# A change to a kernel

A Trainium2 kernel in raw Bass. Each change is traced through the code before it is run; then its result is given, and at the end why.

## The inputs

From the reference program:

~~~python
D_MODEL = 1024
BATCH = 1
SEQ = 256
DEPTH = 2
CHUNK = 64
N_META = 16
N_MIXERS = 2
EPS = 1e-6
GLA_HEADS = 4
GLA_KEY = D_MODEL // 2
GLA_DK = GLA_KEY // GLA_HEADS
GLA_DV = D_MODEL // GLA_HEADS
GLA_GATE_RANK = 16
GLA_TAU = 16.0
GLA_IN = 2 * GLA_KEY + 2 * D_MODEL
ATT_HEADS = 8
ATT_HEAD_DIM = D_MODEL // ATT_HEADS
KV_LATENT = 256
IDX_HEADS = 8
IDX_DIM = 64
TOPK_MAX = 256
Q_BLOCK = 128
DSA_IN = ATT_HEADS * ATT_HEAD_DIM + KV_LATENT + IDX_HEADS * IDX_DIM + IDX_DIM + IDX_HEADS
REL_BUCKETS = 32
REL_MAX_DIST = 128
D_FF = -(-(8 * D_MODEL) // (3 * 256)) * 256
N_GLA = (DEPTH + 1) // 2
N_DSA = DEPTH // 2
PAD = Q_BLOCK - N_META
N_A_LAYERS = DEPTH // 2
N_B_LAYERS = DEPTH - N_A_LAYERS
RMS_EPS = 1e-6
GN_EPS = 1e-5
ROPE_THETA = 10000.0
MASK_VALUE = -1e30
RET_HEADS = 4
RET_QK_DIM = D_MODEL // RET_HEADS
RET_V_DIM = 2 * D_MODEL // RET_HEADS
RET_IN = 2 * RET_HEADS * RET_QK_DIM + 2 * RET_HEADS * RET_V_DIM
MLA_HEADS = 8
MLA_NOPE = 128
MLA_ROPE = 64
def setup_inputs(seed=0):
    out = dict(first_inputs(seed))
    for name, value in second_inputs(seed + 1).items():
        if name != "x":
            out[name + "_2"] = value
    return out
def setup_inputs(seed=0):
    import zlib
    import numpy as np
    out = dict(_drawn_inputs(seed))
    spreads = {}
    factors = {'dsa_g_kv': 3.716,
     'norm_mix_g_2': 4.569,
     'norm_ffn_g_2': 4.986,
     'ret_gn_g_2': 8.0,
     'mla_norm_kv_g_2': 8.0,
     'mla_kv_a_norm_g_2': 8.0,
     'mla_q_a_norm_g_2': 8.0,
     'final_g_2': 2.783}
    for name, (base, spread) in spreads.items():
        noise = np.random.default_rng([zlib.crc32(name.encode()), seed]).standard_normal(out[name].shape)
        drawn = base * np.exp(spread * noise) if base else spread * noise
        out[name] = __import__('jax').numpy.asarray(drawn.astype(out[name].dtype))
    for name, factor in factors.items():
        out[name] = (out[name] * factor).astype(out[name].dtype)
    return out
~~~

## The kernel

This version passes the check below. Parts that the changes do not touch are left out, as marked.

~~~python
from contextlib import ExitStack
import numpy as np
import concourse.bass as bass
from concourse import mybir
F32 = mybir.dt.float32
F32R = mybir.dt.float32r
ALU = mybir.AluOpType
ACT = mybir.ActivationFunctionType
AX = mybir.AxisListType.X
P = 128
T = 272
NM = 16
TQ = 256
D = 1024
# ... lines 15 to 18 left out
NKEY = (144, 272)
MASKED = (80, 208)
# ... lines 21 to 26 left out
BIG = 1.0e30
# ... lines 28 to 44 left out
    def wait_ge(self, sem, v):
        if v > self.top.get(sem.name, 0):
            self.top[sem.name] = v
            self.e.wait_ge(sem, v)
# ... lines 49 to 51 left out
        self.at, self.by, self.value, self.filled = {}, [], [], {}
# ... lines 53 to 58 left out
        self.at[key] = n
# ... lines 60 to 62 left out
    def bank(self, key):
        return self.banks[self.at[key] % 4]
    def full(self, key):
        return self.s_full, self.filled[key]
    def emptied(self, key):
        n = self.at[key]
        return self.sems[self.by[n]], self.value[n]
# ... lines 70 to 76 left out
        self.pair, self.hi, self.lo = pair, pair[:, 0], pair[:, 1]
        self.s_hi, self.s_lo, self.base = s_hi, s_lo, base
def build(nc, A, out):
    ctx = ExitStack()
    with ctx:
# ... lines 82 to 96 left out
        eps6, eps5, one, spare = (small[:, i:i + 1] for i in range(4))
# ... lines 98 to 145 left out
        NE = sum(NKEY)
# ... lines 147 to 188 left out
        m_stat = ar(4, 16)
        KEYS = (slice(0, NKEY[0]), slice(NKEY[0], NE))
        HIDDEN = [slice(KEYS[b].start + MASKED[b], KEYS[b].start + MASKED[b] + 64) for b in range(2)]
# ... lines 192 to 244 left out
        def qrope_slab(W, h0):
            def part(r, j):
                return r[:, j * 384:(j + 1) * 384].rearrange("p (k n) -> p k n", k=6)
            def unit(r, half):
                v = r[:, 0:1536].rearrange("p (a k n) -> p a k n", a=4, k=6)
                return v[:, :, :, 32 * half:32 * half + 32]
            slabs.append(([(lambda r, j=j: part(r, j),
                            W[:, (h0 + j) * 192 + 128:(h0 + j + 1) * 192].rearrange("(k p) n -> p k n", p=P))
                           for j in range(4)],
                          [(lambda r, half=half: unit(r, half), "heads") for half in range(2)]))
        def ffn_slabs(w1, w3, w2):
            for j in range(FC // 2):
                wslab(w1, 0, 8, 256 * j)
                wslab(w3, 0, 8, 256 * j)
            for j in range(4):
                for k0, kc in ((0, 8), (8, 8), (16, 6)):
                    wslab(w2, k0, kc, 256 * j)
        gw = A["gla_w_in"][0]
        gate_slab(A["gla_w_a1"][0])
        for c0 in (512, 768, 0, 256, 1024, 1280, 1536, 1792, 2048, 2304, 2560, 2816):
            wslab(gw, 0, 8, c0)
        for j in range(4):
            wslab(A["gla_w_out"][0], 0, 8, 256 * j)
        fw = A["ffn_w_in"]
        ffn_slabs(fw[0][:, 0:FF], fw[0][:, FF:2 * FF], A["ffn_w_out"][0])
        dw = A["dsa_w_in"][0]
        kidx_slab(dw)
        for c0 in (1024, 1280, 1536):
            wslab(dw, 0, 8, c0)
        head_slab(A["dsa_w_uk"][0])
        head_slab(A["dsa_w_uv"][0])
        for j in range(4):
            wslab(dw, 0, 8, 256 * j)
        for j in range(4):
            row_slab(A["dsa_w_out"][0], 2 * j)
        ffn_slabs(fw[1][:, 0:FF], fw[1][:, FF:2 * FF], A["ffn_w_out"][1])
        rw = A["ret_w_in_2"][0]
        for j in range(4):
            for c0 in (1024 + 256 * j, 256 * j, 2048 + 512 * j, 2304 + 512 * j):
                wslab(rw, 0, 8, c0)
        for j in range(8):
            wslab(rw, 0, 8, 4096 + 256 * j)
        for j in range(4):
            wslab(A["ret_w_o_2"][0], 0, 8, 256 * j)
            wslab(A["ret_w_o_2"][0], 8, 8, 256 * j)
        f1, f3, f2 = A["ffn_w1_2"], A["ffn_w3_2"], A["ffn_w2_2"]
        ffn_slabs(f1[0], f3[0], f2[0])
        wa = A["mla_w_kv_a_2"]
        qa = A["mla_w_q_a_2"][0]
        wslab(qa, 0, 8, 0)
        wslab(wa, 0, 8, 0)
        wslab(wa, 0, 8, 256)
        krope_slab(wa)
        wslab(qa, 0, 8, 256)
# ... lines 299 to 307 stand in the diff
        ffn_slabs(f1[1], f3[1], f2[1])
        units, slab_end, raw_full, filled = [], [], [], [0] * NRAW
        for s, (loads, made) in enumerate(slabs):
            filled[s % NRAW] += 16 * len(loads)
            raw_full.append(filled[s % NRAW])
            for view, kc in made:
                units.append((s, view, kc))
            slab_end.append(len(units) - 1)
        NU = len(units)
        def unit_n(u):
            kc = units[u][2]
            return 8 if kc == "pad" else 6 if kc == "heads" else kc
        def unit_hi(u):
            n = unit_n(u)
            return uh[u % NFIRST][:, 0:n * P].rearrange("p (k n) -> p k n", k=n)
        def unit_lo(u):
            n = unit_n(u)
            return ul[u % NUNIT][:, 0:n * P].rearrange("p (k n) -> p k n", k=n)
        def pieces(u):
            s, view, kc = units[u]
            src = view(raw[s % NRAW])
            if kc == "pad":
                return [(src, slice(0, src.shape[2]))]
            if kc == "heads":
                return [(src[:, g], slice(32 * g, 32 * g + 32)) for g in range(4)]
            return [(src, slice(0, P))]
        PADS = [u for u in range(NU) if units[u][2] == "pad"]
        s_mm, s_ax = sem("s_mm"), sem("s_ax")
        s_dyl, s_myl, s_dout, s_mout = sem("s_dyl"), sem("s_myl"), sem("s_dout"), sem("s_mout")
        lin = Banks(psum[0:4], s_mm, {"D": sem("s_lin_dve"), "A": sem("s_lin_act"), "do": s_dout, "mo": s_mout})
        aux = Banks(psum[4:8], s_ax, {"D": sem("s_aux_dve"), "A": sem("s_aux_act"), "d": s_dyl, "m": s_myl})
        s_raw = [sem(f"s_raw{i}") for i in range(NRAW)]
        s_hi, s_lo, s_pad = sem("s_hi"), sem("s_lo"), sem("s_pad")
        s_const, s_id, s_tab, s_row0, s_row, s_meta, s_mz, s_tsq, s_tr, s_diag, s_a2 = (
            sem(n) for n in ("s_const", "s_id", "s_tab", "s_row0", "s_row", "s_meta", "s_mz", "s_tsq", "s_tr", "s_diag",
                             "s_a2"))
        s_x = [sem(f"s_x{i}") for i in range(2)]
        s_gx = sem("s_gx")
        s_xh, s_xl, s_sq, s_ssq = ([sem(f"{n}{i}") for i in range(9)] for n in ("s_xh", "s_xl", "s_sq", "s_ssq"))
        s_rbc = sem("s_rbc")
        s_silu, s_prod, s_fh, s_fl, s_gsum, s_half = (
            sem(n) for n in ("s_silu", "s_prod", "s_fh", "s_fl", "s_gsum", "s_half"))
        s_gz, s_gv0, s_gact, s_gdve, s_gkd, s_gsq, s_ginv, s_gO, s_gsilu, s_gmul, s_gyh, s_gyl = (
            sem(n) for n in ("s_gz", "s_gv0", "s_gact", "s_gdve", "s_gkd", "s_gsq", "s_ginv", "s_gO", "s_gsilu",
                             "s_gmul", "s_gyh", "s_gyl"))
        (s_dhot, s_dzero, s_bd, s_bias, s_dki, s_dcs, s_dinv, s_dc, s_dch, s_dcl, s_acc, s_best, s_mask,
         s_bm, s_dmax, s_dexp, s_drc, s_dp, s_dyh) = (
            sem(n) for n in ("s_dhot", "s_dzero", "s_bd", "s_bias", "s_dki", "s_dcs", "s_dinv", "s_dc", "s_dch", "s_dcl",
                             "s_acc", "s_best", "s_mask", "s_bm", "s_dmax", "s_dexp", "s_drc", "s_dp", "s_dyh"))
# ... lines 357 to 362 left out
        (s_mzero, s_xkh, s_xkl, s_mcs, s_kr, s_km, s_ckss, s_ckinv, s_ckn, s_xch, s_xcl, s_cqss, s_cqinv, s_cqn, s_xqh,
         s_xql, s_qr, s_mmax, s_mrc, s_mp, s_myh) = (
            sem(n) for n in ("s_mzero", "s_xkh", "s_xkl", "s_mcs", "s_kr", "s_km", "s_ckss", "s_ckinv", "s_ckn", "s_xch",
                             "s_xcl", "s_cqss", "s_cqinv", "s_cqn", "s_xqh", "s_xql", "s_qr", "s_mmax", "s_mrc", "s_mp", "s_myh"))
        s_hg, s_fac, s_out, s_qs = (sem(n) for n in ("s_hg", "s_fac", "s_out", "s_qs"))
# ... lines 368 to 378 left out
        x_cq = Split(aa[:, :, 12:18, :], s_xqh, s_xql)
# ... lines 380 to 382 left out
        def _(e):
# ... lines 384 to 407 left out
            def chunk(key, by, x, n0, n1, k0=0, part=None, pair=False):
                ps = lin.take(w, key, by)
                product(ps, x, n0, n1, k0, True, True, part, pair)
                lin.filled[key] = n_mm
# ... lines 412 to 475 left out
            def ffn(f, n0, between):
# ... lines 477 to 479 left out
                for j in range(FC // 2):
                    for c in range(4):
                        key = (f, "gu"[c // 2], 2 * j + c % 2)
                        if j or c >= 2:
                            chunk(key, "D", x, n0, T, 0, None, f in PAIRED)
# ... lines 485 to 537 left out
            chunk("a1", "D", x, 0, T)
            chunk(("gk", 0), "D", x, 0, T)
# ... lines 540 to 545 left out
            chunk(("gk", 1), "D", x, 0, T)
            gate(0)
            gate(1)
            chunk(("gk", 2), "D", x, 0, T)
            gate(2)
            gate(3)
            chunk(("gk", 3), "D", x, 0, T)
            for c in range(4):
                chunk(("gq", c), "D", x, 0, T)
            for s in range(16):
                chunk(("gv", s) if s < 8 else ("gr", s - 8), "D", x, 0, T)
# ... lines 557 to 576 left out
            def index_head(hd):
# ... lines 578 to 581 left out
                for b in range(2):
                    i = e.matmul(ps[:, KEYS[b]], d_qi[:, c, b * P:(b + 1) * P], d_kim[:, m, 0:NKEY[b]], start=True,
# ... lines 584 to 587 left out
            def dsa_logits(hd):
                w.wait_ge(*lin.emptied(("dq", hd)))
                ps = small(("dL", hd), "D")
                for b in range(2):
                    i = e.matmul(ps[:, KEYS[b]], d_q[hd % 3][:, b * P:(b + 1) * P], d_KT[:, hd, 0:NKEY[b]], start=True,
                                 stop=True)
                done(i, ("dL", hd))
            def weights_turned(stage, hd, E, s_p):
                Eb = [E[:, KEYS[b]] for b in range(2)]
# ... lines 597 to 615 left out
            chunk(("dc", 1), "D", x, 0, T)
# ... lines 617 to 621 left out
            for c in range(4):
                chunk(("di", c), "D", x, NM, T)
# ... lines 624 to 628 left out
            for hd in range(8):
                chunk(("dK", hd), "A", x_c, 0, T, 0, range(2 * (hd % 4), 2 * (hd % 4) + 2))
# ... lines 631 to 634 left out
            for hd in range(8):
                chunk(("dv", hd), "A", x_c, 0, T, 0, range(2 * (hd % 4), 2 * (hd % 4) + 2))
                if hd >= 1:
                    dsa_v(hd - 1)
            for t in range(13):
                if t < 8:
                    chunk(("dq", t), "D", x, NM, T)
# ... lines 642 to 704 left out
                done(e.matmul(ps[:, 0:T], ones[:, :], ssq[1][:, :], start=True, stop=True), "both")
                total(("n", 4), "A", s_ssq[4], 13, ssq[0], TQ)
            for s in range(32):
                hd, r = s // 8, s % 8
                key = ("rkq", hd, r) if r < 4 else ("rv", 4 * hd + r - 4)
                if s == 0:
                    together([key, ("rkq", 0, 1)], x, 0, T, both_totals)
                elif s > 1:
                    chunk(key, "D", x, 0, T)
                if r >= 5:
                    ret_v(4 * hd + r - 5)
                if r == 0 and hd > 0:
                    ret_v(4 * hd - 1)
                ret_after(s)
            for c in range(16):
                chunk(("rg", c), "D", x, 0, T)
                if c == 0:
                    ret_v(15)
                ret_after(32 + c)
            wide("r", y_ret, 0, 2)
            ffn(2, 0, lambda t: None)
            x = norm_x(6)
            def mla_v(c):
                to_tokens(("mv", c), tmp[4 + c % 2], *lin.emptied(("mv", c)))
            def mla_logits(hd):
                w.wait_ge(*lin.emptied(("mn", hd)))
                w.wait_ge(*lin.emptied(("mK", hd)))
                w.wait_ge(s_qr, hd // 4 + 1)
                w.wait_ge(s_qs, 4 * (hd // 4) + 4)
                w.wait_ge(s_km, 4)
                ps = small(("mL", hd), "A")
                for b in range(2):
                    n = NKEY[b]
                    blk = slice(b * P, (b + 1) * P)
                    e.matmul(ps[:, KEYS[b]], m_q[hd % 3][:, blk], m_KT[:, hd, 0:n], start=True, stop=False)
                    i = e.matmul(ps[:, KEYS[b]], m_qr[:, hd // 2, blk], m_km[:, hd % 2, 0:n], start=False, stop=True)
                done(i, ("mL", hd))
            together([("ma", 0), ("ma", 1)], x, NM, T, lambda: total(("n", 6), "A", s_ssq[6], 13, ssq[0], T))
            for c in range(4):
                chunk(("mc", c), "D", x_k, 0, T)
            chunk("mkr", "D", x_k, 0, T)
            for c in range(2, 6):
                chunk(("ma", c), "D", x, NM, T)
                if c == 3:
                    total("mct", "A", s_ckss, 7, ssq[1], T)
            for hd in range(8):
                chunk(("mK", hd), "A", x_ck, 0, T)
                if hd >= 1:
                    mla_v(hd - 1)
# ... lines 754 to 765 stand in the diff
                    rows("m", y_mla, [t - 8])
                if 0 <= t - 4 < 8:
                    attended("m", t - 4, m_vt, m_pt[(t - 4) % 2])
                if 0 <= t - 3 < 8:
                    weights_turned("m", t - 3, m_E[(t - 3) % 4], s_mp)
                if 0 <= t - 1 < 8:
                    mla_logits(t - 1)
            rows("m", y_mla, [5, 6, 7])
            outs = {}
            def turn(k):
                for b in range(2):
                    n = 2 * (k // 4) + b
                    key = ("res", n)
                    if n not in outs:
                        outs[n] = small(key, "AD"[n // 2])
                    w.wait_ge(s_hg, k + 1)
                    i = e.transpose(outs[n][:, (k % 4) * P:(k % 4) * P + P], e_hg[:, k, b * P:(b + 1) * P], ident)
                    if k % 4 == 3:
                        done(i, key)
            x = norm_x(7)
            together([(3, "g", 0), (3, "g", 1)], x, NM, T, lambda: total(("n", 7), "A", s_ssq[7], 13, ssq[0], TQ), True)
            for j in range(FC // 2):
                for c in range(4):
                    if j or c >= 2:
                        chunk((3, "gu"[c // 2], 2 * j + c % 2), "D", x, NM, T, 0, None, True)
            y = ffn_y(3)
            for j in range(4):
                for p in range(3):
                    for c in range(2):
                        key = (3, "o", 2 * j + c)
                        ps = lin.take(w, key, "D") if p == 0 else lin.bank(key)
                        product(ps, y, NM, T, 8 * p, p == 0, p == 2, None, j < 3)
                        lin.filled[key] = n_mm
                        if p == 2 and 2 * j + c >= 2:
                            turn(2 * j + c - 2)
            turn(6)
            turn(7)
            ps = lin.take(w, "fac", "A")
            w.wait_ge(s_ssq[8], 13)
            for b in range(2):
                i = e.matmul(ps[:, b:b + 1], ssq[0][:, b * P:(b + 1) * P], ones[:, 0:1], start=True, stop=True)
            i.then_inc(s_mm, 1)
            n_mm += 1
            lin.filled["fac"] = n_mm
        @block.scalar
        def _(e):
            w = Seen(e)
            u = 0
            def hi():
                nonlocal u
                if u == NU:
                    return
                s = units[u][0]
                w.wait_ge(s_raw[s % NRAW], raw_full[s])
                if u >= NFIRST:
                    w.wait_ge(s_mm, unit_end[u - NFIRST])
                if u in PADS:
                    w.wait_ge(s_pad, 2 * PADS.index(u) + 2)
                for a, cols in pieces(u):
                    i = e.activation(unit_hi(u)[:, :, cols], a, ACT.Copy)
                i.then_inc(s_hi, 1)
                u += 1
# ... lines 828 to 1072 left out
            for t in range(14):
# ... lines 1074 to 1082 left out
                if 0 <= hd < 8:
                    for b in range(2):
                        Eb = d_E[hd % 5][:, KEYS[b]]
# ... lines 1086 to 1159 left out
                    ret_v(14 + c)
                ret_after(31 + c)
                if c >= 1:
                    ret_y_hi(c - 1)
                w.wait_ge(*lin.emptied(("rg", c)))
                if c >= 2:
                    w.wait_ge(s_rmul, c - 1)
                e.activation(r_kept[c % 2], tmp[1 + c % 3][:, :], ACT.Silu).then_inc(s_rsilu, 1)
            ret_y_hi(15)
            wide("r", 2, 5, 0, lambda k: G(gcol["norm_ffn_g_2"] + k))
            ffn(2, 0, lambda t: None)
            wide(2, 3, 6, NM, lambda k: G(gcol["norm_mix_g_2"] + 8 + k))
            def mla_v(c):
                to_tokens(("mv", c), m_vt[:, :, c * P:(c + 1) * P], s_mzero, 2)
            hi()
            w.wait_ge(*lin.full((2, "o", KC - 1)))
            for k in range(KC):
                w.wait_ge(*lin.emptied((2, "o", k)))
                e.activation(ah[:, k, :], h[:, k, :], ACT.Copy, scale=G(gcol["mla_norm_kv_g_2"] + k)).then_inc(s_xkh, 1)
            hi()
            root(("n", 6), float(D), eps6, rbc[:, :])
            for c in range(4):
                hi()
            hi()
            for c in range(2, 6):
                hi()
                if c == 4:
                    root("mct", 512.0, eps6, rst[0][:, :])
                if c == 5:
                    for k in range(4):
                        w.wait_ge(s_ckn, k + 1)
                        e.activation(ah[:, 8 + k, :], m_ck[:, k, :], ACT.Copy).then_inc(s_xch, 1)
            for hd in range(8):
                hi()
                if hd == 4:
                    root("mqt", 768.0, eps6, rst[1][:, 0:TQ])
                    table(ACT.Exp)
                if hd == 5:
                    for k in range(6):
                        w.wait_ge(s_cqn, k + 1)
                        e.activation(ah[:, 12 + k, NM:T], m_cq[:, k, :], ACT.Copy).then_inc(s_xqh, 1)
                key = ("mK", hd)
                w.wait_ge(*lin.full(key))
                e.activation(m_KT[:, hd, :], lin.bank(key)[:, 0:T], ACT.Copy).then_inc(lin.empties(key, "A"), 1)
                hi()
                if hd >= 1:
                    mla_v(hd - 1)
                key = ("mv", hd)
                w.wait_ge(*lin.full(key))
# ... lines 1209 to 1219 stand in the diff
                    weights_turned("m", t - 4, m_pt[(t - 4) % 2])
                if 0 <= t - 5 < 8:
                    y_hi("m", t - 5, s_myh)
                hd = t - 2
                if 0 <= hd < 8:
                    key = ("mL", hd)
                    w.wait_ge(s_mmax, 5 * hd + 5)
                    if hd >= 4:
                        w.wait_ge(*aux.full(("mP", hd - 4, 1)))
                    for b in range(2):
                        i = e.activation(m_E[hd % 4][:, KEYS[b]], aux.bank(key)[:, KEYS[b]], ACT.Exp,
# ... lines 1231 to 1236 stand in the diff
                    if t >= 3:
                        w.wait_ge(*aux.full(("mL", t - 3)))
                    e.activation(m_q[t % 3], lin.bank(key)[:, 0:TQ], ACT.Copy).then_inc(lin.empties(key, "A"), 1)
            rows_h(s_mout, 7, lambda k: G(gcol["norm_ffn_g_2"] + 8 + k))
            ffn(3, NM, lambda t: None)
            table(ACT.Sqrt)
            for j in range(4):
                for p in range(3):
                    for c in range(2):
                        hi()
                        if p == 2:
                            k = 2 * j + c
                            w.wait_ge(*lin.emptied((3, "o", k)))
                            e.activation(e_hg[:, k, :], h[:, k, NM:T], ACT.Copy, scale=G(gcol["final_g_2"] + k)).then_inc(
                                s_hg, 1)
            w.wait_ge(*lin.full("fac"))
            e.activation(e_fac, lin.bank("fac")[:, 0:2], ACT.Sqrt, bias=eps6[:, :], scale=1.0 / D).then_inc(
                lin.empties("fac", "A"), 1)
            for b in range(2):
                key = ("res", b)
                w.wait_ge(s_fac, 1)
                w.wait_ge(*aux.full(key))
                e.activation(e_res[:, b, :], aux.bank(key)[:, :], ACT.Copy, scale=e_fac[:, b:b + 1]).then_inc(
                    aux.empties(key, "A"), 1)
        @block.vector
        def _(e):
            w = Seen(e)
            u = 0
            n_acc = n_best = 0
            def lo():
                nonlocal u
                if u == NU:
                    return
                w.wait_ge(s_hi, u + 1)
                if u >= NUNIT:
                    w.wait_ge(s_mm, unit_end[u - NUNIT])
                for a, cols in pieces(u):
                    i = e.tensor_tensor(unit_lo(u)[:, :, cols], a, unit_hi(u)[:, :, cols].bitcast(F32), ALU.subtract)
                i.then_inc(s_lo, 1)
                u += 1
            def x_lo(i, k, n0, g):
                w.wait_ge(s_xh[i], k + 1)
                e.scalar_tensor_tensor(xl[:, k, n0:T], h[:, k, n0:T], g, xh[:, k, n0:T].bitcast(F32), ALU.mult,
                                       ALU.subtract).then_inc(s_xl[i], 1)
            def scaled(key, dst, n0=0):
                w.wait_ge(*lin.full(key))
                e.tensor_tensor(dst, lin.bank(key)[:, 0:T - n0], rbc[:, n0:T], ALU.mult).then_inc(lin.empties(key, "D"), 1)
            def inverse(i, n0):
                w.wait_ge(*aux.emptied(("n", i)))
                e.reciprocal(rbc[:, n0:T], rbc[:, n0:T]).then_inc(s_rbc, 1)
                w.wait_ge(s_rbc, i)
            def add_h(stage, k, n0):
                key = (stage, "o", k)
                w.wait_ge(*lin.full(key))
                if stage in PAIRED:
                    ps, t, at = lin.bank(key), tmp[4 + k % 2][:, 0:TQ], 14 * PAIRED.index(stage) + 2 * k
                    if k < 6:
                        e.tensor_reduce(t, ps.rearrange("p (a n) -> p n a", a=2), AX, ALU.add).then_inc(s_half, 1)
# ... lines 1295 to 1300 left out
                    e.tensor_tensor(h[:, k, NM:T], h[:, k, NM:T], t, ALU.add).then_inc(lin.empties(key, "D"), 1)
# ... lines 1302 to 1346 left out
            def ffn(f, n0, between):
                n = T - n0
                def sums(key, t):
                    w.wait_ge(*lin.full(key))
                    e.tensor_reduce(t, lin.bank(key).rearrange("p (a n) -> p n a", a=2), AX, ALU.add).then_inc(
# ... lines 1352 to 1409 left out
            e.reciprocal(token, token).then_inc(s_tr, 1)
# ... lines 1411 to 1430 left out
                        e.tensor_copy(S[:, 0, :], ps[:, 0:256]).then_inc(aux.empties(key, "D"), 1)
# ... lines 1432 to 1436 left out
            def gla_normed(c):
                w.wait_ge(*aux.emptied(("gt", c)))
                r = rst[c % 2][:, :]
                e.reciprocal(r, r).then_inc(s_ginv, 1)
# ... lines 1441 to 1524 left out
            def index_head(hd):
                nonlocal n_acc
                w.wait_ge(*aux.emptied(("dI", hd)))
                for b in range(2):
                    t, acc = d_relu[hd % 3][:, KEYS[b]], d_acc[:, KEYS[b]]
# ... lines 1530 to 1536 left out
            def best_eight(k):
                for b in range(2):
                    w.wait_ge(s_best, 4 * k + 1 + b)
                    e.max(d_best[:, b, :], d_acc[:, KEYS[b]]).then_inc(s_best, 1)
                for b in range(2):
                    cur = d_acc[:, KEYS[b]]
# ... lines 1543 to 1569 left out
            for c in range(4):
# ... lines 1571 to 1578 left out
                if c == 2:
                    w.wait_ge(*aux.emptied("dct"))
                    e.reciprocal(rst[0][:, :], rst[0][:, :]).then_inc(s_dinv, 1)
# ... lines 1582 to 1598 left out
            for b in range(2):
                w.wait_ge(s_acc, 15 + b)
                e.memset(d_acc[0:64, HIDDEN[b]], OUT_OF_REACH).then_inc(s_best, 1)
# ... lines 1602 to 1606 left out
            for t in range(14):
# ... lines 1608 to 1612 left out
                if t == 1:
                    w.wait_ge(s_best, 34)
                    e.tensor_scalar(d_acc, d_acc, -2.5e38, -BIG, ALU.is_ge, ALU.mult).then_inc(s_mask, 1)
                hd = t - 4
                if 0 <= hd < 8:
                    w.wait_ge(s_dexp, 2 * hd + 2)
                    e.reciprocal(d_stat[:, 3, 2 * hd:2 * hd + 2], d_stat[:, 2, 2 * hd:2 * hd + 2]).then_inc(s_drc, 1)
# ... lines 1620 to 1624 left out
                if 0 <= hd < 8:
# ... lines 1626 to 1631 left out
                    e.tensor_tensor(E, aux.bank(key)[:, 0:NE], d_bias[:, hd, :], ALU.add).then_inc(aux.empties(key, "D"), 1)
                    w.wait_ge(*aux.emptied(key))
                    for b in range(2):
                        e.tensor_reduce(d_stat[:, 0, 2 * hd + b:2 * hd + b + 1], E[:, KEYS[b]], AX, ALU.max).then_inc(
# ... lines 1636 to 1682 left out
                e.tensor_tensor(tmp[last][:, 0:n], p1, s1, ALU.mult).then_inc(lin.empties(k1, "D"), 1)
                e.tensor_tensor(tmp[last + 1][:, 0:n], p2, c1, ALU.mult).then_inc(lin.empties(k2, "D"), 1)
# ... lines 1685 to 1689 left out
            def ret_after(s):
# ... lines 1691 to 1710 left out
                if 0 <= hd < 4 and r == 3:
                    root = rst[(hd + 1) % 2][:, :]
                    w.wait_ge(*aux.emptied(("rr", hd)))
                    e.reciprocal(root, root).then_inc(s_rinv, 1)
# ... lines 1715 to 1724 left out
            for s in range(32):
# ... lines 1726 to 1735 left out
                    e.tensor_tensor(rq, rq, ps[:, NM:T], ALU.add).then_inc(aux.empties("both", "D"), 1)
                if s == 2:
                    w.wait_ge(s_rms, 1)
                    e.reciprocal(rbc[:, :], rbc[:, :]).then_inc(s_rbc, 1)
# ... lines 1740 to 1744 left out
                if s == 7:
                    w.wait_ge(*aux.emptied(("n", 4)))
                    e.reciprocal(r4, r4).then_inc(s_jr, 1)
# ... lines 1748 to 1783 left out
            scaled(("ma", 0), m_cq[:, 0, :], NM)
            scaled(("ma", 1), m_cq[:, 1, :], NM)
            e.tensor_tensor(m_cs, cst[:, C_COSM:C_COSM + T], rbc[:, :], ALU.mult).then_inc(s_mcs, 1)
            e.tensor_tensor(m_sn, cst[:, C_SINM:C_SINM + T], rbc[:, :], ALU.mult).then_inc(s_mcs, 1)
            for c in range(4):
                lo()
                scaled(("mc", c), m_ck[:, c, :])
            lo()
            w.wait_ge(*lin.full("mkr"))
            w.wait_ge(s_mcs, 2)
            ps = lin.bank("mkr")
            low, high = slice(0, 32), slice(32, 64)
            e.tensor_tensor(tmp[0][low, :], ps[low, 0:T], m_cs[low, :], ALU.mult)
            e.tensor_tensor(tmp[1][low, :], ps[high, 0:T], m_sn[high, :], ALU.mult)
            e.tensor_tensor(tmp[2][low, :], ps[low, 0:T], m_sn[low, :], ALU.mult)
            e.tensor_tensor(tmp[3][low, :], ps[high, 0:T], m_cs[high, :], ALU.mult).then_inc(lin.empties("mkr", "D"), 1)
            w.wait_ge(*lin.emptied("mkr"))
            w.wait_ge(s_mzero, 1)
            for m in range(2):
                for n, op in ((0, ALU.subtract), (2, ALU.add)):
                    rows_ = slice(64 * m + 16 * n, 64 * m + 16 * n + 32)
                    e.tensor_tensor(m_km[rows_, m, :], tmp[n][low, :], tmp[n + 1][low, :], op).then_inc(s_km, 1)
            for c in range(2, 6):
                lo()
                if c == 4:
                    w.wait_ge(*aux.emptied("mct"))
                    e.reciprocal(rst[0][:, :], rst[0][:, :]).then_inc(s_ckinv, 1)
                    w.wait_ge(s_ckinv, 1)
                    for k in range(4):
                        e.scalar_tensor_tensor(m_ck[:, k, :], m_ck[:, k, :], G(gcol["mla_kv_a_norm_g_2"] + k),
                                               rst[0][:, :], ALU.mult, ALU.mult).then_inc(s_ckn, 1)
                if c == 5:
                    for k in range(4):
                        w.wait_ge(s_xch, k + 1)
                        e.tensor_tensor(al[:, 8 + k, :], m_ck[:, k, :], ah[:, 8 + k, :].bitcast(F32),
                                        ALU.subtract).then_inc(s_xcl, 1)
                scaled(("ma", c), m_cq[:, c, :], NM)
            for hd in range(8):
                lo()
                if hd == 4:
                    w.wait_ge(*aux.emptied("mqt"))
                    e.reciprocal(rst[1][:, 0:TQ], rst[1][:, 0:TQ]).then_inc(s_cqinv, 1)
                    w.wait_ge(s_cqinv, 1)
                    for k in range(6):
                        e.scalar_tensor_tensor(m_cq[:, k, :], m_cq[:, k, :], G(gcol["mla_q_a_norm_g_2"] + k),
                                               rst[1][:, 0:TQ], ALU.mult, ALU.mult).then_inc(s_cqn, 1)
                if hd == 5:
                    for k in range(6):
                        w.wait_ge(s_xqh, k + 1)
# ... lines 1833 to 1841 stand in the diff
                rope(TQ, ("mr", a, 0), ("mr", a, 1), NM, T, cst[:, C_COSM + NM:C_COSM + T], cst[:, C_SINM + NM:C_SINM + T],
                     2 + 2 * a)
                w.wait_ge(*lin.emptied(("mr", a, 0)))
                for g in range(4):
                    rows_ = slice(32 * g, 32 * g + 32)
# ... lines 1847 to 1875 stand in the diff
                for p in range(3):
                    for c in range(2):
                        lo()
                        if p == 2:
                            add_h(3, 2 * j + c, NM)
                            if j == 3:
                                square(3, 2 * j + c, 8, NM)
            w.wait_ge(*lin.emptied("fac"))
            e.reciprocal(e_fac, e_fac).then_inc(s_fac, 1)
            w.wait_ge(s_fac, 1)
            for n in (2, 3):
                w.wait_ge(*aux.full(("res", n)))
                e.tensor_scalar(e_res[:, n, :], aux.bank(("res", n))[:, :], e_fac[:, n - 2:n - 1], None, ALU.mult).then_inc(
                    aux.empties(("res", n), "D"), 1)
        @block.gpsimd
        def _(e):
            w = Seen(e)
            def pad(u):
                if u >= NFIRST:
                    w.wait_ge(s_mm, unit_end[u - NUNIT])
                e.memset(uh[u % NFIRST][:, :].bitcast(F32), 0.0).then_inc(s_pad, 1)
                e.memset(ul[u % NUNIT][:, :].bitcast(F32), 0.0).then_inc(s_pad, 1)
            def squares(i, stage, n0, between=None):
                total = ssq[0][:, 0:T - n0]
                w.wait_ge(*aux.full(("n", i - 1)))
                for k in range(KC):
                    src, sq = h[:, k, n0:T], sqt[:, k % 2, 0:T - n0]
                    if k == 6 and between is not None:
                        pad(between)
                    if k < 6:
                        if stage in ("d", "m"):
                            w.wait_ge(s_dout if stage == "d" else s_mout, k + 1)
                        else:
                            w.wait_ge(*lin.emptied((stage, "o", k)))
                        if i == 4 and k >= 3:
                            w.wait_ge(s_both, k - 1)
                        e.tensor_tensor(sq if k else total, src, src, ALU.mult).then_inc(s_ssq[i], 1)
                        w.wait_ge(s_ssq[i], 2 * k)
                    else:
                        w.wait_ge(s_sq[i], k - 5)
                        w.wait_ge(s_ssq[i], k + 5)
                    if i == 4 and k == 1:
                        w.wait_ge(s_both, 1)
                    if k:
                        e.tensor_tensor(total, total, sq, ALU.add).then_inc(s_ssq[i], 1)
            e.memset(g_stage[0:P - NM, 0, :], 0.0).then_inc(s_mz, 1)
            pad(0)
            e.memset(g_a2, 0.0).then_inc(s_gz, 1)
            e.memset(g_vt[:, 0, :], 0.0).then_inc(s_gv0, 1)
# ... lines 1925 to 1957 left out
            for hd in range(8):
                E = d_E[hd % 5]
                w.wait_ge(s_drc, hd + 1)
                for b in range(2):
                    Eb = E[:, KEYS[b]]
# ... lines 1963 to 1978 left out
                total = ssq[1][:, :]
                w.wait_ge(*aux.full(("rm", hd - 1) if hd else "both"))
                w.wait_ge(*aux.emptied(("rO", 4 * hd + 1)))
                e.tensor_tensor(total, o[0], o[1], ALU.add).then_inc(s_rsum, 1)
                for v in (2, 3):
                    w.wait_ge(*aux.emptied(("rO", 4 * hd + v)))
                    w.wait_ge(s_rsum, 3 * hd + v - 1)
                    e.tensor_tensor(total, total, o[v], ALU.add).then_inc(s_rsum, 1)
            def ret_squares(hd):
                total = ssq[2][:, :]
                if hd:
                    w.wait_ge(*aux.full(("rr", hd - 1)))
                for v in range(4):
                    o, sq = r_kq[:, OC[4 * hd + v], :], sqt[:, v % 2, :]
                    w.wait_ge(s_rsub, 4 * hd + v + 1)
                    e.tensor_tensor(sq if v else total, o, o, ALU.mult).then_inc(s_rsq, 1)
                    if v:
                        w.wait_ge(s_rsq, 7 * hd + 2 * v)
                        e.tensor_tensor(total, total, sq, ALU.add).then_inc(s_rsq, 1)
            def ret_y_lo(c):
                w.wait_ge(s_ryh, c + 1)
                e.tensor_tensor(al[:, c, :], r_kq[:, OC[c], :], ah[:, c, :].bitcast(F32), ALU.subtract).then_inc(s_ryl, 1)
            for hd in range(4):
                if hd >= 2:
                    ret_squares(hd - 2)
                ret_rope(hd, 0)
                ret_rope(hd, 1)
                if hd >= 1:
                    ret_sum(hd - 1)
            ret_squares(2)
            for c in range(16):
                if c == 4:
                    ret_sum(3)
                if c == 7:
                    ret_squares(3)
                ret_y_lo(c)
            squares(5, "r", 0)
            e.memset(m_km, 0.0).then_inc(s_mzero, 1)
            e.memset(m_vt[:, 0, :], 0.0).then_inc(s_mzero, 1)
            squares(6, 2, 0)
            pad(PADS[2])
            def low_rank_squares(total, src, key, first, s_sum, n):
                for k, c in enumerate(first):
                    sq = sqt[:, k % 2, 0:n]
                    w.wait_ge(*lin.emptied((key, c)))
                    e.tensor_tensor(sq if k else total, src[:, c, :], src[:, c, :], ALU.mult).then_inc(s_sum, 1)
                    if k:
                        w.wait_ge(s_sum, 2 * k)
                        e.tensor_tensor(total, total, sq, ALU.add).then_inc(s_sum, 1)
# ... lines 2028 to 2034 stand in the diff
                    to = slice(64 * (g % 2) + 32, 64 * (g % 2) + 64)
# ... lines 2036 to 2043 stand in the diff
                    Eb = E[:, KEYS[b]]
                    e.tensor_scalar(Eb, Eb, m_stat[:, 3, 2 * hd + b:2 * hd + b + 1], None, ALU.mult).then_inc(s_mp, 1)
            squares(7, "m", NM)
            squares(8, 3, NM)
        @block.sync
        def _(e):
            w = Seen(e)
            def bias_part(i):
                b, q = i % 2, i // 2 * NR
                w.wait_ge(s_bd, 16)
                e.dma_start(d_bias[q:q + NR, :, KEYS[b]], bass.AP(biasd.tensor, 255 - P * b - q, [
                    [LB, NR], [NR * (LB + 1), 8], [1, NKEY[b]]])).then_inc(s_bias, 16)
            e.dma_start(cst[:, 0:P], A["c_tab"][:, 0:P]).then_inc(s_id, 16)
            for b in range(2):
                e.dma_start(g_stage[:, 1 + b, :], A["x"][0, b * P:(b + 1) * P, :]).then_inc(s_x[b], 16)
            for s, (loads, made) in enumerate(slabs):
                if s == NRAW:
                    for r0, n, src in rows[1:]:
                        e.dma_start(grow[r0:r0 + n, :], src).then_inc(s_row, 16)
                    e.dma_start(cst[:, P:C_END], A["c_tab"][:, P:C_END]).then_inc(s_tab, 16)
                if s >= NRAW:
                    w.wait_ge(s_hi, slab_end[s - NRAW] + 1)
                    w.wait_ge(s_lo, slab_end[s - NRAW] + 1)
                for view, src in loads:
                    e.dma_start(view(raw[s % NRAW]), src).then_inc(s_raw[s % NRAW], 16)
                if 31 <= s < 31 + 2 * (P // NR):
                    bias_part(s - 31)
            for b in range(2):
                for half in range(2):
                    n = 2 * half + b
                    w.wait_ge(*aux.emptied(("res", n)))
                    e.dma_start(out[0, b * P:(b + 1) * P, half * 512:(half + 1) * 512], e_res[:, n, :]).then_inc(s_out, 16)
            e.wait_ge(s_out, 64)
def tables():
    f = np.float32
    tab = np.zeros((P, C_END), f)
    tab[:, C_ID:C_ID + P] = np.eye(P, dtype=f)
    pos = np.arange(T, dtype=f)
    def angles(dim):
        inv = f(1.0) / (f(10000.0) ** (np.arange(0, dim, 2, dtype=f) / f(dim)))
        return inv.astype(f)[:, None] * pos[None, :]
    ang = angles(256)
    tab[:, C_COSR:C_COSR + T] = np.cos(ang)
    tab[:, C_SINR:C_SINR + T] = np.sin(ang)
    ang = np.tile(angles(64), (4, 1))
    tab[:, C_COSM:C_COSM + T] = np.cos(ang)
    tab[:, C_SINM:C_SINM + T] = np.sin(ang)
    scan = np.ones(T, f)
    scan[[0, 16, 80, 144, 208]] = 0
    tab[:, C_SCAN:C_SCAN + T] = scan
# ... lines 2094 to 2101 left out
    chunk = np.where(np.arange(T) < NM, 0, 1 + (np.arange(T) - NM) // 64)
    for hd in range(4):
        log_g = np.log1p(-np.exp2(-5.0 - hd))
        for w in range(3):
# ... lines 2106 to 2108 left out
            m = np.where(chunk[j][:, None] <= chunk[i][None, :], m, 0.0)
            dec[:RSIZE[w], hd, DOFF[w]:DOFF[w] + NI[w]] = m
    return tab, hot, dec.reshape(P, 4 * DW)
_INS = ["x", "meta", "norm_mix", "norm_ffn", "norm_final", "gla_w_in", "gla_w_a1", "gla_w_a2", "gla_b_a", "gla_g_out",
        "gla_w_out", "dsa_w_in", "dsa_g_kv", "dsa_w_uk", "dsa_w_uv", "dsa_w_out", "rel_bias", "ffn_w_in", "ffn_w_out",
        "meta_2", "norm_mix_g_2", "norm_ffn_g_2", "ret_w_in_2", "ret_gn_g_2", "ret_w_o_2", "mla_norm_kv_g_2",
        "mla_w_kv_a_2", "mla_kv_a_norm_g_2", "mla_w_kv_b_2", "mla_w_q_a_2", "mla_q_a_norm_g_2", "mla_w_q_b_2",
# ... lines 2116 to 2120 left out
    arrays, A = {}, {}
# ... lines 2122 to 2125 left out
        A[name] = nc.dram_tensor("in_" + name, a.shape, F32, kind="ExternalInput").ap()
# ... lines 2127 to 2130 left out
~~~

## The check

Each version is built for the chip and then run in the instruction-level simulator with its race detector on. The run must end, and the outputs must be finite and agree with the reference within bounds. A version can fail by a data race, a semaphore race, a deadlock, NaN or inf, wrong values, a read of memory that it has not written, or a refusal by the build. The simulator fills memory that was never written with NaN and refuses most reads of bytes that still belong to an earlier tile.

## Change 1, to the kernel above

~~~diff
--- before.py
+++ after.py
@@ -299,9 +299,9 @@
         wslab(qa, 0, 8, 512)
         for j in range(4):
             kvb_slab(A["mla_w_kv_b_2"], 512 * j)
-        for j in range(2):
-            qrope_slab(A["mla_w_q_b_2"][0], 4 * j)
         for j in range(4):
+            if j < 2:
+                qrope_slab(A["mla_w_q_b_2"][0], 4 * j)
             qnope_slab(A["mla_w_q_b_2"][0], 2 * j)
         for j in range(4):
             row_slab(A["mla_w_o_2"][0], 2 * j)
@@ -754,12 +754,13 @@
                 chunk(("mv", hd), "A", x_ck, 0, T)
                 if hd == 3:
                     total("mqt", "A", s_cqss, 11, ssq[2], TQ)
-            for a in range(2):
-                chunk(("mr", a, 0), "D", x_cq, NM, T)
-                if a == 0:
-                    mla_v(7)
-                chunk(("mr", a, 1), "D", x_cq, NM, T)
+            chunk(("mr", 0, 0), "D", x_cq, NM, T)
+            mla_v(7)
+            chunk(("mr", 0, 1), "D", x_cq, NM, T)
             for t in range(13):
+                if t == 2:
+                    chunk(("mr", 1, 0), "D", x_cq, NM, T)
+                    chunk(("mr", 1, 1), "D", x_cq, NM, T)
                 if t < 8:
                     chunk(("mn", t), "A", x_cq, NM, T)
                 else:
@@ -1209,11 +1210,9 @@
                 if hd >= 2:
                     w.wait_ge(*aux.full(("mv", hd - 2)))
                 e.activation(tmp[4 + hd % 2][:, :], lin.bank(key)[:, 0:T], ACT.Copy).then_inc(lin.empties(key, "A"), 1)
-            for a in range(2):
-                hi()
-                hi()
-                if a == 0:
-                    mla_v(7)
+            hi()
+            hi()
+            mla_v(7)
             for t in range(13):
                 hi()
                 if 0 <= t - 4 < 8:
@@ -1231,6 +1230,9 @@
                                          bias=m_stat[:, 1, 2 * hd + b:2 * hd + b + 1], scale=192.0 ** -0.5,
                                          accum_out=m_stat[:, 2, 2 * hd + b:2 * hd + b + 1])
                     i.then_inc(aux.empties(key, "A"), 1)
+                if t == 2:
+                    hi()
+                    hi()
                 if t < 8:
                     key = ("mn", t)
                     w.wait_ge(*lin.full(key))
@@ -1833,9 +1835,7 @@
                         e.tensor_tensor(al[:, 12 + k, NM:T], m_cq[:, k, :], ah[:, 12 + k, NM:T].bitcast(F32),
                                         ALU.subtract).then_inc(s_xql, 1)
                 lo()
-            for a in range(2):
-                lo()
-                lo()
+            def q_rope(a):
                 if a == 1:
                     w.wait_ge(s_qr, 1)
                     w.wait_ge(*aux.full(("mv", 7)))
@@ -1847,29 +1847,44 @@
                     to = slice(64 * (g % 2), 64 * (g % 2) + 32)
                     i = e.tensor_tensor(m_qr[to, 2 * a + g // 2, :], tmp[0][rows_, 0:TQ], tmp[1][rows_, 0:TQ], ALU.subtract)
                 i.then_inc(s_qr, 1)
+            def mla_highest(hd):
+                ps = aux.bank(("mL", hd))
+                w.wait_ge(*aux.full(("mL", hd)))
+                for b in range(2):
+                    e.memset(ps[0:64, HIDDEN[b]], -BIG).then_inc(s_mmax, 1)
+                for b in range(2):
+                    w.wait_ge(s_mmax, 5 * hd + 1 + b)
+                    e.tensor_reduce(m_stat[:, 0, 2 * hd + b:2 * hd + b + 1], ps[:, KEYS[b]], AX, ALU.max).then_inc(
+                        s_mmax, 1)
+                w.wait_ge(s_mmax, 5 * hd + 4)
+                e.tensor_scalar(m_stat[:, 1, 2 * hd:2 * hd + 2], m_stat[:, 0, 2 * hd:2 * hd + 2], -(192.0 ** -0.5),
+                                None, ALU.mult).then_inc(s_mmax, 1)
+            def mla_inverse(hd):
+                w.wait_ge(*aux.emptied(("mL", hd)))
+                e.reciprocal(m_stat[:, 3, 2 * hd:2 * hd + 2], m_stat[:, 2, 2 * hd:2 * hd + 2]).then_inc(s_mrc, 1)
+            lo()
+            lo()
+            q_rope(0)
             for t in range(13):
+                if t == 3:
+                    mla_highest(1)
                 lo()
-                hd = t - 3
-                if 0 <= hd < 8:
-                    w.wait_ge(*aux.emptied(("mL", hd)))
-                    e.reciprocal(m_stat[:, 3, 2 * hd:2 * hd + 2], m_stat[:, 2, 2 * hd:2 * hd + 2]).then_inc(s_mrc, 1)
+                if t == 2:
+                    mla_highest(0)
+                    lo()
+                    mla_inverse(0)
+                    q_rope(1)
+                if t == 3:
+                    mla_inverse(1)
+                    lo()
+                if 2 <= t - 3 < 8:
+                    mla_inverse(t - 3)
                 if 0 <= t - 4 < 8:
                     rest_turned("m", t - 4, m_pt[(t - 4) % 2])
                 if 0 <= t - 5 < 8:
                     y_lo("m", t - 5, s_myh)
-                hd = t - 2
-                if 0 <= hd < 8:
-                    ps = aux.bank(("mL", hd))
-                    w.wait_ge(*aux.full(("mL", hd)))
-                    for b in range(2):
-                        e.memset(ps[0:64, HIDDEN[b]], -BIG).then_inc(s_mmax, 1)
-                    for b in range(2):
-                        w.wait_ge(s_mmax, 5 * hd + 1 + b)
-                        e.tensor_reduce(m_stat[:, 0, 2 * hd + b:2 * hd + b + 1], ps[:, KEYS[b]], AX, ALU.max).then_inc(
-                            s_mmax, 1)
-                    w.wait_ge(s_mmax, 5 * hd + 4)
-                    e.tensor_scalar(m_stat[:, 1, 2 * hd:2 * hd + 2], m_stat[:, 0, 2 * hd:2 * hd + 2], -(192.0 ** -0.5),
-                                    None, ALU.mult).then_inc(s_mmax, 1)
+                if 2 <= t - 2 < 8:
+                    mla_highest(t - 2)
             rows_h("m", s_mout, 7, lambda k: G(gcol["norm_ffn_g_2"] + 8 + k))
             ffn(3, NM, lambda t: None)
             for j in range(4):
@@ -2028,7 +2043,7 @@
             low_rank_squares(ssq[1][:, :], m_ck, "mc", range(4), s_ckss, T)
             w.wait_ge(s_ckss, 7)
             low_rank_squares(ssq[2][:, 0:TQ], m_cq, "ma", range(6), s_cqss, TQ)
-            for a in range(2):
+            def q_rope(a):
                 w.wait_ge(*lin.emptied(("mr", a, 1)))
                 for g in range(4):
                     rows_ = slice(32 * g, 32 * g + 32)
@@ -2036,8 +2051,11 @@
                     w.wait_ge(s_qs, 4 * a + g)
                     e.tensor_tensor(m_qr[to, 2 * a + g // 2, :], tmp[2 + 2 * a][rows_, 0:TQ], tmp[3 + 2 * a][rows_, 0:TQ],
                                     ALU.add).then_inc(s_qs, 1)
-            w.wait_ge(s_qs, 8)
+                w.wait_ge(s_qs, 4 * a + 4)
+            q_rope(0)
             for hd in range(8):
+                if hd == 1:
+                    q_rope(1)
                 E = m_E[hd % 4]
                 w.wait_ge(s_mrc, hd + 1)
                 for b in range(2):
~~~

### Trace

1. The diff, hunk by hunk.
- Slabs: the order becomes qrope(0), qnope(0), qrope(4), qnope(2), qnope(4), qnope(6). This alters unit numbers, `raw` slots and `raw_full`.
- TensorE: the chunks ("mr",1,0) and ("mr",1,1) move into the loop at t == 2, ahead of ("mn",2). This alters the `lin` bank rotation and the `s_mm` counts.
- ScalarE, first hunk: two `hi()` and `mla_v(7)` stay before the loop.
- ScalarE, second hunk: two more `hi()` at t == 2, after Exp of head 0.
- VectorE: the rope body becomes `q_rope(a)`. `mla_highest` and `mla_inverse` are split out, and the order at t = 2 and t = 3 changes. This touches `tmp[0..5]`, `m_qr`, `m_stat`, `s_qr`, `s_mmax` and `s_mrc`.
- GpSimd: `q_rope(1)` moves to hd == 1, and `w.wait_ge(s_qs, 4 * a + 4)` ends each call.

2. Does the unit order match the chunk order? Let U be the first qrope unit. A qrope slab makes two units (`for half in range(2)`). `qnope_slab` is left out; eight "mn" chunks over four slabs give two units each. Slab order: U, U+1 rope 0; U+2, U+3 heads 0 and 1; U+4, U+5 rope 1; U+6..U+11 heads 2..7; U+12 onward `w_o` rows. TensorE issues mr00, mr01, mn0 (t=0), mn1 (t=1), mr10, mr11, mn2 (t=2), mn3 (t=3), and so on. The two orders agree, so each chunk meets its own weights.

3. Unit counts on ScalarE. Counted without a lead, before the loop: U, U+1. Then, still without a lead, t=0: U+2; t=1: U+3; t=2 top: U+4, then U+5 and U+6 after Exp(0); t=3: U+7 (mn3); t=12: U+16. The old code gave 4 + 13 = 17 units, U..U+16 without a lead. The total is unchanged, and mn_t has its high part by step t.

4. Unit counts on VectorE. Before the loop: U, U+1. Then t=0: U+2; t=1: U+3; t=2: U+4 and U+5; t=3: U+6 and U+7; t=4: U+8; t=12: U+16. Again 17 units. U+6 (mn2) now gets its low part only at vector t=3, after `mla_highest(1)`.

5. Semaphore values. `mla_highest` runs for 0 (t=2), 1 (t=3), 2 (t=4) up to 7 (t=9), five increments each, so `s_mmax` reaches 5·hd+5 in head order. `mla_inverse` runs for 0 (t=2), 1 (t=3), nothing at t=4 since t−3 = 1 < 2, then 2 (t=5) up to 7 (t=10). `s_mrc` reaches hd+1 in order. `s_qr` gives 1, then 2, and `s_qs` gives 4, then 8. All counts match the waits.

6. Does vector t=2 close a cycle? Take both streams without a lead: `lo` U+4 needs `s_hi` from ScalarE's t=2 top `hi()`, which precedes Exp(0). `mla_highest(0)` needs mL0, issued at tensor t=1 after mn1. mn1 needs `lo` U+3, done at vector t=1. mL0 needs `s_qr` 1, `s_qs` 4 and mn0 emptied at scalar t=0, all earlier. Exp(0) waits `s_mmax` 5 and then runs. `hi` U+5 follows, so the second `lo` passes. `mla_inverse(0)` waits for emptied mL0, which Exp(0) gives. `q_rope(1)` needs mr10 and mr11, which need units U+4 and U+5, both made by then. No cycle forms.

7. The `lin` banks. Writing n for mr00's index: mr01 n+1, mn0 n+2, mn1 n+3, mr10 n+4, mr11 n+5, mn2 n+6, mn3 n+7, mn4 n+8, mn5 n+9. mr10 reuses mr00's bank, emptied in `q_rope(0)`. mn2 reuses mn0's bank. mn4 and mn5 reuse the rope-1 banks, emptied at vector t=2. The "D" emptier order is mr0 then mr1, and the "A" order is mn0, mn1 and so on, so the counts keep their order. The body of `take` is left out.

8. Vector t=3. `mla_highest(1)` needs mL1, issued at tensor t=2 after mn2. mn2 uses unit U+6, and `lo` U+6 stands after `mla_highest(1)` in the vector stream. Does mn2 wait for the low part of U+6? `chunk` calls `product(ps, x, n0, n1, k0, True, True, part, pair)`, whose body is left out. The order inside tensor t=2 is printed: mr10, mr11, `chunk(("mn", t), ...)`, and `mla_logits(t - 1)` last. So mL1 is queued behind mn2.

9. Check against the passing code. There the units were U..U+3 rope and U+4+t for mn_t. Vector step t began with `lo()` for U+4+t, and the maximum of head t−2 came at the end of the step. mL(t−2) is issued at tensor step t−1, behind mn(t−1), whose low part came at vector step t−1. The low part was one step ahead of the need. In the new code the same relation holds from t=4 on, where `lo` U+8 (mn4) precedes `mla_highest(2)`, and mL2 follows mn3 (U+7, made at t=3). At t=3 the relation is broken.

10. Recount of the `lo()` calls at t=2. The lines are `lo()` at the top, then `mla_highest(0)`, `lo()`, `mla_inverse(0)`, `q_rope(1)`. That is two calls, U+4 and U+5. At t=3 the lines are `mla_highest(1)`, `lo()` for U+6, `mla_inverse(1)`, `lo()` for U+7. The count of step 4 stands.

11. Does the count start where assumed? The printed vector loop `for hd in range(8)` holds two `lo()` per trip for mK and mv, 16 units, matching 16 chunks. Before it, ScalarE shows `hi()` before the `s_xkh` loop and `hi()` after it for ma0 and ma1, then 4, 1 and 4 calls for mc, mkr and ma2..5, with no unit of lead visible. VectorE shows `lo()` directly before `scaled(("mc", c), ...)` and before `w.wait_ge(*lin.full("mkr"))`. These lines fit a lead of zero or more, and a lead would be set in lines left out. The reordering tells more: in `for c in range(4): lo(); scaled(...)` the stream ends with `if u == NU: return`, a guard on both `hi` and `lo` that only fires when calls outnumber units, which means the streams run ahead of the chunks. With a lead of one, the calls before the loop make U+1 and U+2, and t=2 makes U+5 and U+6. Step 4's numbering, and steps 8 to 10 with it, then shift by one: U+6 exists before `mla_highest(1)`, and the cycle does not form.

12. Recheck with lead one. ScalarE: t=2 top makes U+5, and U+6 and U+7 follow Exp(0). VectorE: t=2 top makes U+5; the second `lo` (U+6) follows `mla_highest(0)`, and its high part follows Exp(0). With a lead of one, this would explain the placement of `mla_highest(0)` between the calls. U+6's slot wait on `unit_end[u - NUNIT]` names mr10 or earlier, which is reachable. At t=3, `lo` U+7 follows `mla_highest(1)`, and mL1 is queued behind mn2, not behind mn3. Consistent.

13. GpSimd. hd 0 waits `s_mrc` 1, given before vector `q_rope(1)`. GpSimd `q_rope(1)` waits for emptied mr11. mL4 waits `s_qs` 8 and `s_qr` 2. `weights_turned` of head 1 at tensor t=4 needs GpSimd hd 1, after `q_rope(1)`, which is reachable.

14. Moved writes. `q_rope(1)` writes `tmp[0]`, `tmp[1]`, `tmp[4]` and `tmp[5]` behind `s_qr` 1 and `aux.full(("mv", 7))`. It writes `m_qr[:, 2..3]`, while mL0..3 read chunks 0 and 1. Whether `attended` or `y_lo` use `tmp` or alias `m_qr` lies in lines left out.

15. Weighing. The counts and bank orders close. The cycle at vector t=3 depends on the lead, and the `u == NU` guard points to a lead that removes it. The riskiest new access is `q_rope(1)`'s write of `tmp[4..5]`, closed by `w.wait_ge(*aux.full(("mv", 7)))`. The forecast is a pass, with deadlock the next most likely result.

Verdict before the run: it passes the check (chance of passing: 66 in 100).

### Result

The version failed with a data race.

~~~text
RaceCondition: Serialization hazard (Pool instruction with Q7 core 2 writing SBUF partitions 32-47 then Pool instruction with Q7 core 0 writing SBUF partitions 32-47): the earlier instruction is Pool instruction #240 and engine Pool is only synchronized with Pool instructions through #238 when the current instruction issues; two Q7 cores both reading, or both writing, the same 16 SBUF partitions at the same time can corrupt data and hang the Pool engine (seen on trn2 hardware). Make the Pool engine wait for the earlier instruction's completion before it issues the current one.
Earlier instruction:
I-17813 :  PL TensorScalarPtr out=[dt.float32@arena_set+7728:[[13760, 128], [1, 272]]] in=[dt.float32@arena_set+7728:[[13760, 128], [1, 272]], dt.float32@arena_set+12113:[[13760, 128], [1, 1]]] op0=AluOpType.mult reverse0=False op1=AluOpType.bypass reverse1=False apply_transpose=False is_tensor_scalar_addr=False is_scalar_tensor_tensor=False is_tensor_tensor_scan=False negate_second_output=False  update:S[s_mp]++1
Current instruction:
I-17815 :  PL TensorTensor wait:S[s_lin_dve]>=277 out=[dt.float32@arena_set+441600:[[13760, 32], [1, 256]]] in=[dt.float32@tmp_set+1088:[[1632, 32], [1, 256]], dt.float32@tmp_set+1360:[[1632, 32], [1, 256]]] op=AluOpType.add  update:S[s_qs]++1
~~~

## Trying a fix

Instruction #240 is head 0's second multiply, `E[:, KEYS[1]]`: 272 columns, 128 partitions, update `s_mp`. Q7 core 2 writes its partitions 32-47. The current instruction is the first add of `q_rope(1)`: offset 441600 is 32 rows of 13760 plus 1280, so it starts at partition 32 and core 0 writes 32-47. Its waits cover `lin.emptied(("mr", 1, 1))` and `s_qs` 4, which ends at the last add of `q_rope(0)`, #238. Nothing on the Pool queue waits for #239 and #240. The change's `if hd == 1: q_rope(1)` set this off; formerly all adds preceded the multiplies. A repair must supply a Pool wait on head 0's two `s_mp` increments before `q_rope(1)`. Going back, the closing wait on `s_qs` 8 already orders the adds before head 1's multiplies.

~~~diff
--- before.py
+++ after.py
@@ -2056,4 +2056,5 @@
             for hd in range(8):
                 if hd == 1:
+                    w.wait_ge(s_mp, 2)
                     q_rope(1)
                 E = m_E[hd % 4]
~~~

Each head adds two to `s_mp`, so the count 2 means both multiplies of head 0 have finished before any add starts at partition 32. Later increments come after this wait, so the count cannot be met early. Head 0 needs only `s_mrc` 1, given before the vector `q_rope(1)`, so no cycle is added. The remaining risk is a second fault in the moved slabs, units or `tmp` writes, partly in left-out lines; a pass is more likely. Chance of passing: 85 in 100.

The patched version passed the check.

The run confirms that waiting for `s_mp` 2 before `q_rope(1)` removes the reported race, and that no second fault shows in the simulator; the patched version was not run on a chip. The patch cures the fault. Every moved line stays in its new place, and what is given up is any overlap of head 0's two scales with the adds of rope 1. The try's "must" was too strong: a completion wait that reaches the Pool queue through another engine, or `q_rope(1)` called before head 0's scales with its closing wait kept, would order them as well.

## Why change 1 failed

The rule that decides the case comes from the message and from the Trainium skill's "GPSIMD Engine Reference": consecutive Pool instructions are no barrier between Q7 cores, and two cores must not both read, or both write, the same 16 SBUF partitions at once, even in different columns. Before the change, the `s_qs` chain and `w.wait_ge(s_qs, 8)` protected these lines. On trn2, whether the two cores meet depends on timing.

The trace in hindsight. Step 13 visited the place and tested only progress: "GpSimd hd 1, after `q_rope(1)`, which is reachable." It never listed the new neighbours on the GpSimd queue. The printed code showed what to test: the add reads `rows_` and writes the shifted `to`, each g waits on `s_qs`, and the change puts `w.wait_ge(s_qs, 4 * a + 4)` after the adds. That guards the exit and leaves the entry side open to the scales that increment `s_mp`.

Step 14 checked VectorE's `tmp` writes and TensorE's readers of `m_qr`, so step 15 named the wrong riskiest access.

Step 11 took the `u == NU` guard as proof of a lead, which is only a hint. Step 12's "mr10 or earlier" needs `NUNIT`, which is not printed. The deadlock ranked second is absent from the patched version's simulator run, and that version keeps the same VectorE order. If `product` waits for the low part of its unit, this tells against the numbering without a lead in step 4 and against step 9's "At t=3 the relation is broken." The lines that would settle the lead and that wait are left out.

To carry over. When a Pool compute instruction is moved among other Pool work, count the Q7 cores from the start partition of each operand. Where one core of it and a different core of another Pool instruction, before or after it, both read or both write the same 16 SBUF partitions, check that a completion wait, direct or through another engine, or an explicit drain separates the two instructions. A wait that a helper such as `Seen` drops as already met orders nothing new.
